# A change to a kernel

A Trainium2 kernel in Tile. Each change is traced through the code before it is run; then its result is given, and at the end why.

## The inputs

From the reference program:

~~~python
D_MODEL = 1024
BATCH = 1
SEQ = 512
DEPTH = 1
D_MIX = D_MODEL
ATT_WIDTH = D_MIX // 2
SSM_WIDTH = D_MIX - ATT_WIDTH
ATT_HEAD_DIM = 64
ATT_V_DIM = 2 * ATT_HEAD_DIM
ATT_HEADS = ATT_WIDTH // ATT_V_DIM
Q_BLOCK = 128
SSM_GROUP = 16
SSM_GROUPS = SSM_WIDTH // SSM_GROUP
SSM_STATE = 64
DT_MIN = 1e-3
DT_MAX = 1e-1
D_FF = 2816
D_IN = 3 * ATT_WIDTH + SSM_WIDTH
EPS = 1e-6
kernel_name = "hybrid_diffattn_s5_macaron_layer"
~~~

The reference program's inputs, by name, type and shape:

~~~text
x: float32 [1, 512, 1024]
ff1_pre_g: float32 [1, 1024]
ff1_w_gate: float32 [1, 1024, 2816]
ff1_w_up: float32 [1, 1024, 2816]
ff1_w_down: float32 [1, 2816, 1024]
ff1_post_g: float32 [1, 1024]
mix_pre_g: float32 [1, 1024]
w_in: float32 [1, 1024, 2048]
lambda_q1: float32 [1, 64]
lambda_k1: float32 [1, 64]
lambda_q2: float32 [1, 64]
lambda_k2: float32 [1, 64]
attn_subln_g: float32 [1, 128]
ssm_a_re: float32 [1, 32, 64]
ssm_a_im: float32 [1, 32, 64]
ssm_log_dt: float32 [1, 32]
ssm_b_re: float32 [1, 32, 64, 16]
ssm_b_im: float32 [1, 32, 64, 16]
ssm_c_re: float32 [1, 32, 16, 64]
ssm_c_im: float32 [1, 32, 16, 64]
ssm_d: float32 [1, 512]
ssm_w_glu: float32 [1, 512, 512]
ssm_b_glu: float32 [1, 512]
ssm_norm_g: float32 [1, 512]
w_out: float32 [1, 1024, 1024]
mix_post_g: float32 [1, 1024]
ff2_pre_g: float32 [1, 1024]
ff2_w_gate: float32 [1, 1024, 2816]
ff2_w_up: float32 [1, 1024, 2816]
ff2_w_down: float32 [1, 2816, 1024]
ff2_post_g: float32 [1, 1024]
~~~

## The kernel

This version passes the check below.

~~~python
from contextlib import ExitStack
import concourse.bass as bass
import concourse.tile as tile
from concourse import mybir
from concourse.masks import make_causal_mask, make_identity
from concourse._compat import with_exitstack
F32 = mybir.dt.float32
F32R = mybir.dt.float32r
BF16 = mybir.dt.bfloat16
I32 = mybir.dt.int32
AF = mybir.ActivationFunctionType
ALU = mybir.AluOpType
AX = mybir.AxisListType
P = 128
SEQ, DM, FF = 512, 1024, 2816
NT = SEQ // P
KD = DM // P
NF = FF // P
HEADS, HD, VD = 4, 64, 128
GROUPS, STATE, CH = 32, 64, 16
SW = GROUPS * CH
GP = GROUPS // 2
TC = 8
NC = SEQ // TC
EPS = 1e-6
LAM_INIT = 0.2
MASK = -1e30
STEPS = 3
PSLOTS = 8
@with_exitstack
def hybrid_layer(
    ctx: ExitStack,
    tc: tile.TileContext,
    x, ff1_pre_g, ff1_w_gate, ff1_w_up, ff1_w_down, ff1_post_g,
    mix_pre_g, w_in, lambda_q1, lambda_k1, lambda_q2, lambda_k2, attn_subln_g,
    ssm_a_re, ssm_a_im, ssm_log_dt, ssm_b_re, ssm_b_im, ssm_c_re, ssm_c_im,
    ssm_d, ssm_w_glu, ssm_b_glu, ssm_norm_g, w_out, mix_post_g,
    ff2_pre_g, ff2_w_gate, ff2_w_up, ff2_w_down, ff2_post_g,
    out,
):
    nc = tc.nc
    act, dve, pool, pe, sp = nc.scalar, nc.vector, nc.gpsimd, nc.tensor, nc.sync
    const = ctx.enter_context(tc.tile_pool(name="const", bufs=1))
    ring = ctx.enter_context(tc.tile_pool(name="ring", bufs=4))
    heap = ctx.enter_context(tc.tile_pool(name="heap", bufs=15))
    gains = ctx.enter_context(tc.tile_pool(name="gains", bufs=2))
    tmp = ctx.enter_context(tc.tile_pool(name="tmp", bufs=6))
    small = ctx.enter_context(tc.tile_pool(name="small", bufs=1))
    psum = ctx.enter_context(tc.tile_pool(name="psum", bufs=4, space=bass.MemoryType.PSUM))
    dram = ctx.enter_context(tc.tile_pool(name="dram", bufs=1, space=bass.MemoryType.DRAM))
    def page(shape, dtype=F32, name="page"):
        return heap.tile(shape, dtype, tag="page", name=name)
    def scratch(shape, dtype=F32, name="scratch"):
        return tmp.tile(shape, dtype, tag="scratch", name=name)
    def tiny(n, name="tiny", bufs=None, dtype=F32):
        return small.tile([P, n], dtype, tag=f"{name}{n}", name=name, bufs=bufs)
    def bank(tag="m", name="bank"):
        return psum.tile([P, 512], F32, tag=tag, name=name)
    ident = const.tile([P, P], F32, name="ident")
    make_identity(nc, ident)
    identb = const.tile([P, P], BF16, name="identb")
    pool.tensor_copy(identb, ident)
    cmask = const.tile([P, P], BF16, name="cmask")
    make_causal_mask(nc, cmask, MASK)
    mhalf = const.tile([P, 1], F32, name="mhalf")
    pool.memset(mhalf, -0.5)
    x_sb = [const.tile([P, DM], F32, name=f"x{t}") for t in range(NT)]
    for t in range(NT):
        act.dma_start(out=x_sb[t], in_=x[0, t * P:(t + 1) * P, :])
    def gain_row(g, n, name):
        tl = gains.tile([P, n], F32, tag="gain", name=name)
        pool.dma_start(out=tl, in_=g[0:1, 0:n].broadcast_to([P, n]))
        return tl
    def split(raw, wh, wl):
        act.copy(wh, raw)
        dve.tensor_tensor(wl, raw, wh.bitcast(F32), ALU.subtract)
    def weights(src, shape):
        raw = ring.tile(shape, F32, tag="raw", name="raw", bufs=3)
        sp.dma_start(out=raw, in_=src)
        wh = ring.tile(shape, F32R, tag="wh", name="wh")
        wl = ring.tile(shape, F32R, tag="wl", name="wl")
        split(raw, wh, wl)
        return wh, wl
    def mm3(ps, a, b, start, stop):
        pe.matmul(ps, a[0], b[0], start=start, stop=False)
        pe.matmul(ps, a[0], b[1], start=False, stop=False)
        pe.matmul(ps, a[1], b[0], start=False, stop=stop)
    def rsqrt_of(parts, eps):
        r = tiny(1, "rinv", bufs=8)
        if len(parts) == 2:
            s = tiny(1, "ssum", bufs=8)
            pool.tensor_tensor(s, parts[0], parts[1], ALU.add)
        else:
            s = parts[0]
        pool.tensor_scalar(r, s, eps, None, ALU.add)
        pool.tensor_tensor(r, r, mhalf, ALU.pow)
        return r
    def sum_sq(src, scale):
        junk = scratch(list(src.shape), BF16, "junk")
        s = tiny(1, "ss", bufs=12)
        act.activation(junk, src, AF.Square, scale=scale, accum_out=s)
        return s
    class Normed:
        def __init__(self, gain):
            self.g = gain_row(gain, DM, "pre_g")
            self.hi = [page([P, 4, SEQ], F32R, "xn_hi") for _ in range(2)]
            self.lo = [page([P, 4, SEQ], F32R, "xn_lo") for _ in range(2)]
        def tile(self, t):
            xt = x_sb[t]
            ss = [sum_sq(xt[:, h * 512:(h + 1) * 512], 1.0 / 32) for h in range(2)]
            r = rsqrt_of(ss, EPS)
            for h in range(2):
                xs = scratch([P, 512], F32, "xs")
                cs = slice(h * 512, (h + 1) * 512)
                dve.scalar_tensor_tensor(xs, xt[:, cs], r, self.g[:, cs], ALU.mult, ALU.mult)
                ps = bank(name="ps_xn")
                for k in range(4):
                    pe.transpose(ps[:, k * P:(k + 1) * P], xs[:, k * P:(k + 1) * P], ident)
                pv = ps.rearrange("p (k t) -> p k t", k=4)
                hi = self.hi[h][:, :, t * P:(t + 1) * P]
                act.copy(hi, pv)
                dve.tensor_tensor(self.lo[h][:, :, t * P:(t + 1) * P], pv, hi.bitcast(F32), ALU.subtract)
        def get(self, k, a=0, b=SEQ):
            return self.hi[k // 4][:, k % 4, a:b], self.lo[k // 4][:, k % 4, a:b]
    def col_weights(w, c0):
        return weights(w[0, :, c0:c0 + P].rearrange("(k p) c -> p k c", p=P), [P, KD, P])
    def col_mm(ps, w, xn, a, b):
        for k in range(KD):
            mm3(ps[:, a:b], (w[0][:, k, :], w[1][:, k, :]), xn.get(k, a, b), k == 0, k == KD - 1)
    def row_products(lhs, w, nf, c0, last, done, hooks={}):
        acc = [bank("acc", "acc") for _ in range(NT)]
        units = {}
        def rhs(f):
            if f // 2 not in units:
                src = w[0, (f // 2) * 256:(f // 2) * 256 + 256, c0:c0 + 512]
                units[f // 2] = weights(src.rearrange("(f p) c -> p f c", p=P), [P, 2, 512])
            u = units[f // 2]
            return u[0][:, f % 2, :], u[1][:, f % 2, :]
        def step(f, t):
            hi, lo = lhs(f)
            ts = slice(t * P, (t + 1) * P)
            mm3(acc[t], (hi[:, ts], lo[:, ts]), rhs(f), f == 0, f == nf - 1)
        for f in range(nf - last):
            for t in range(NT):
                step(f, t)
            if f in hooks:
                hooks[f]()
        for t in range(NT):
            for f in range(nf - last, nf):
                step(f, t)
            done(t, acc[t])
    def out_block(lhs, w, nf, last, gain, half, finished, hooks={}):
        g = gain_row(gain, DM, "post_g")
        keep = page([P, NT, 512], F32, "half0")
        ss0 = {}
        sc, eps = (1.0 / 16, 4 * EPS) if half else (1.0 / 32, EPS)
        def done0(t, ps):
            ss0[t] = sum_sq(ps, sc)
            dve.tensor_tensor(keep[:, t, :], ps, g[:, 0:512], ALU.mult)
        def done1(t, ps):
            ss1 = sum_sq(ps, sc)
            r = rsqrt_of([ss0[t], ss1], eps)
            h1 = scratch([P, 512], F32, "h1")
            dve.tensor_tensor(h1, ps, g[:, 512:1024], ALU.mult)
            dve.scalar_tensor_tensor(x_sb[t][:, 0:512], keep[:, t, :], r, x_sb[t][:, 0:512], ALU.mult, ALU.add)
            dve.scalar_tensor_tensor(x_sb[t][:, 512:1024], h1, r, x_sb[t][:, 512:1024], ALU.mult, ALU.add)
            finished(t)
        row_products(lhs, w, nf, 0, last, done0)
        row_products(lhs, w, nf, 512, last, done1, hooks)
    def gate_up(xn, w_gate, w_up, tick=None):
        h = {}
        def finish(f, ps_g, ps_u):
            if f % 2 == 0:
                h[f // 2] = page([P, 2, 2, SEQ], F32R, "h")
            sg = scratch([P, SEQ], F32, "sg")
            act.activation(sg, ps_g, AF.Silu)
            hf = scratch([P, SEQ], F32, "hf")
            dve.tensor_tensor(hf, sg, ps_u, ALU.mult)
            hi, lo = h[f // 2][:, f % 2, 0, :], h[f // 2][:, f % 2, 1, :]
            act.copy(hi, hf)
            dve.tensor_tensor(lo, hf, hi.bitcast(F32), ALU.subtract)
        lead = 2
        first = []
        for f in range(lead):
            for w in (w_gate, w_up):
                first.append((bank("acc", "ps_gu"), col_weights(w, f * P)))
        for a, b in ((0, 256), (256, 512)):
            for ps, wu in first:
                col_mm(ps, wu, xn, a, b)
        for f in range(lead):
            finish(f, first[2 * f][0], first[2 * f + 1][0])
        for f in range(lead, NF):
            pair = []
            for w in (w_gate, w_up):
                ps = bank("acc", "ps_gu")
                col_mm(ps, col_weights(w, f * P), xn, 0, SEQ)
                pair.append(ps)
                if tick:
                    tick()
            finish(f, *pair)
        return lambda f: (h[f // 2][:, f % 2, 0, :], h[f // 2][:, f % 2, 1, :])
    def horner(z, coefs, n, name):
        acc = tiny(n, name)
        dve.tensor_scalar(acc, z, coefs[0], coefs[1], ALU.mult, ALU.add)
        for c in coefs[2:]:
            dve.tensor_tensor(acc, acc, z, ALU.mult)
            dve.tensor_scalar(acc, acc, c, None, ALU.add)
        return acc
    MAGIC = 12582912.0
    def round_to_int(z, scale, n):
        k = tiny(n, "rk")
        dve.tensor_scalar(k, z, scale, None, ALU.mult)
        dve.tensor_scalar(k, k, MAGIC, None, ALU.add)
        dve.tensor_scalar(k, k, MAGIC, None, ALU.subtract)
        return k
    def reduced(z, k, parts, n):
        r = tiny(n, "rr")
        src = z
        for c in parts:
            dve.scalar_tensor_tensor(r, k, -c, src, ALU.mult, ALU.add)
            src = r
        return r
    def exp_rows(o, z, n):
        y = tiny(n, "ey")
        dve.tensor_scalar(y, z, 175.0, -174.0, ALU.min, ALU.max)
        dve.tensor_scalar(y, y, 0.5, None, ALU.mult)
        k = round_to_int(y, 1.4426950408889634, n)
        r = reduced(y, k, (0.693359375, -2.12194440e-4), n)
        p = horner(r, (1.9875691500e-4, 1.3981999507e-3, 8.3334519073e-3, 4.1665795894e-2,
                       1.6666665459e-1, 5.0000001201e-1), n, "ep")
        dve.tensor_tensor(p, p, r, ALU.mult)
        dve.tensor_tensor(p, p, r, ALU.mult)
        dve.tensor_tensor(p, p, r, ALU.add)
        dve.tensor_scalar(p, p, 1.0, None, ALU.add)
        ki = tiny(n, "eki", dtype=I32)
        dve.tensor_scalar(k, k, 127.0, None, ALU.add)
        dve.tensor_copy(ki, k)
        dve.tensor_single_scalar(ki, ki, 23, ALU.logical_shift_left)
        dve.tensor_tensor(p, p, ki.bitcast(F32), ALU.mult)
        dve.tensor_tensor(o, p, p, ALU.mult)
    def sincos_rows(s_out, c_out, z, n):
        k = round_to_int(z, 0.6366197723675814, n)
        r = reduced(z, k, (1.5703125, 4.837512969970703125e-4, 7.5497899548918821e-8), n)
        z2 = tiny(n, "z2")
        dve.tensor_tensor(z2, r, r, ALU.mult)
        s = horner(z2, (-1.9515295891e-4, 8.3321608736e-3, -1.6666654611e-1), n, "sp")
        dve.tensor_tensor(s, s, z2, ALU.mult)
        dve.tensor_tensor(s, s, r, ALU.mult)
        dve.tensor_tensor(s, s, r, ALU.add)
        c = horner(z2, (2.443315711809948e-5, -1.388731625493765e-3, 4.166664568298827e-2), n, "cp")
        dve.tensor_tensor(c, c, z2, ALU.mult)
        dve.tensor_scalar(c, c, -0.5, None, ALU.add)
        dve.tensor_tensor(c, c, z2, ALU.mult)
        dve.tensor_scalar(c, c, 1.0, None, ALU.add)
        ki = tiny(n, "ski", bufs=2, dtype=I32)
        dve.tensor_copy(ki, k)
        kn = tiny(n, "ski", bufs=2, dtype=I32)
        dve.tensor_single_scalar(kn, ki, 1, ALU.add)
        def bits(src, b, scale, add):
            m = tiny(n, "skm", bufs=1, dtype=I32)
            dve.tensor_single_scalar(m, src, b, ALU.bitwise_and)
            f = tiny(n, "skf", bufs=4)
            dve.tensor_copy(f, m)
            dve.tensor_scalar(f, f, scale, add, ALU.mult, ALU.add)
            return f
        odd = bits(ki, 1, 1.0, 0.0)
        even = bits(ki, 1, -1.0, 1.0)
        ssign = bits(ki, 2, -1.0, 1.0)
        csign = bits(kn, 2, -1.0, 1.0)
        for dst, a, b, sg in ((s_out, s, c, ssign), (c_out, c, s, csign)):
            t1 = tiny(n, "st", bufs=2)
            t2 = tiny(n, "st", bufs=2)
            dve.tensor_tensor(t1, a, even, ALU.mult)
            dve.tensor_tensor(t2, b, odd, ALU.mult)
            dve.tensor_tensor(t1, t1, t2, ALU.add)
            dve.tensor_tensor(dst, t1, sg, ALU.mult)
    def cmul_rows(o, a, b):
        t = tiny(2 * GP, "cm_t").rearrange("p (r g) -> p r g", r=2)
        u = tiny(2 * GP, "cm_u").rearrange("p (r g) -> p r g", r=2)
        dve.tensor_tensor(t, a, b[:, 0:1, :].broadcast_to([P, 2, GP]), ALU.mult)
        dve.tensor_tensor(u, a, b[:, 1:2, :].broadcast_to([P, 2, GP]), ALU.mult)
        dve.tensor_tensor(o[:, 0, :], t[:, 0, :], u[:, 1, :], ALU.subtract)
        dve.tensor_tensor(o[:, 1, :], t[:, 1, :], u[:, 0, :], ALU.add)
    def cmul_wide(o_re, o_im, a_re, a_im, f, g0, ng, inner):
        fr = f[:, 0, g0:g0 + ng].unsqueeze(2).broadcast_to([P, ng, inner])
        fi = f[:, 1, g0:g0 + ng].unsqueeze(2).broadcast_to([P, ng, inner])
        t = [pslot([P, ng, inner], F32, "cw") for _ in range(2)]
        dve.tensor_tensor(t[0], a_re, fr, ALU.mult)
        pool.tensor_tensor(t[1], a_im, fi, ALU.mult)
        dve.tensor_tensor(o_re, t[0], t[1], ALU.subtract)
        t = [pslot([P, ng, inner], F32, "cw") for _ in range(2)]
        dve.tensor_tensor(t[0], a_re, fi, ALU.mult)
        pool.tensor_tensor(t[1], a_im, fr, ALU.mult)
        dve.tensor_tensor(o_im, t[0], t[1], ALU.add)
    class Ssm:
        pass
    S = Ssm()
    slots = []
    def pslot(shape, dtype=F32, name=""):
        if not slots:
            for _ in range(PSLOTS // 4):
                pg = page([P, 4, 512], F32, "pslots")
                slots.extend(pg[:, j, :] for j in range(4))
        sl = slots[len(slots) and pslot.n % len(slots)]
        pslot.n += 1
        n = 1
        for d in shape[1:]:
            n *= d
        sl = sl[0:shape[0], 0:n]
        if len(shape) == 3:
            sl = sl.rearrange("p (a b) -> p a b", a=shape[1])
        if len(shape) == 4:
            sl = sl.rearrange("p (a b c) -> p a b c", a=shape[1], b=shape[2])
        return sl
    pslot.n = 0
    def ssm_small():
        rows = pslot([GP, 3, P], F32, "ssm_rows")
        sp.dma_start(out=rows[:, 0, :], in_=ssm_a_re[0].rearrange("(g two) p -> g (two p)", two=2))
        sp.dma_start(out=rows[:, 1, :], in_=ssm_a_im[0].rearrange("(g two) p -> g (two p)", two=2))
        ldt = const.tile([GP, 2], F32, name="ldt")
        sp.dma_start(out=ldt, in_=ssm_log_dt[0].rearrange("(g two) -> g two", two=2))
        dve.tensor_copy(rows[:, 2, :].rearrange("g (two p) -> g two p", two=2),
                        ldt.unsqueeze(2).broadcast_to([GP, 2, STATE]))
        lamv = pslot([P, 4, HD], F32, "lamv")
        for i, v in enumerate((lambda_q1, lambda_k1, lambda_q2, lambda_k2)):
            pool.dma_start(out=lamv[:, i, :], in_=v[0:1, :].broadcast_to([P, HD]))
        ps = bank(name="ps_par")
        for i in range(3):
            pe.transpose(ps[:, i * GP:(i + 1) * GP], rows[:, i, :], ident[0:GP, 0:GP])
        yield
        lam = const.tile([P, 2, GP], F32, name="lam")
        dve.tensor_copy(lam, ps[:, 0:2 * GP].rearrange("p (r g) -> p r g", r=2))
        args = const.tile([P, GP + 2], F32, name="exp_args")
        dve.tensor_copy(args[:, 0:GP], ps[:, 2 * GP:3 * GP])
        lp = pslot([P, 2, HD], F32, "lamp")
        dve.tensor_tensor(lp, lamv[:, 0:4:2, :], lamv[:, 1:4:2, :], ALU.mult)
        dve.tensor_reduce(args[:, GP:GP + 2], lp, AX.X, ALU.add)
        ex = const.tile([P, GP + 2], F32, name="exp_vals")
        yield
        exp_rows(ex, args, GP + 2)
        yield
        dt = ex[:, 0:GP]
        S.coef = const.tile([P, 2], F32, name="coef")
        pool.memset(S.coef[:, 0:1], 1.0)
        dve.tensor_tensor(S.coef[:, 1:2], ex[:, GP + 1:GP + 2], ex[:, GP:GP + 1], ALU.subtract)
        dve.tensor_scalar(S.coef[:, 1:2], S.coef[:, 1:2], -LAM_INIT, None, ALU.add)
        zr, zi = tiny(GP, "zr"), tiny(GP, "zi")
        dve.tensor_tensor(zr, lam[:, 0, :], dt, ALU.mult)
        dve.tensor_tensor(zi, lam[:, 1, :], dt, ALU.mult)
        mag = const.tile([P, GP], F32, name="mag")
        exp_rows(mag, zr, GP)
        yield
        ph = [const.tile([P, 2, GP], F32, name=f"phase{i}") for i in range(10)]
        sincos_rows(ph[0][:, 1, :], ph[0][:, 0, :], zi, GP)
        yield
        a = [const.tile([P, 2, GP], F32, name=f"a{i}") for i in range(3)]
        dve.tensor_tensor(a[0], ph[0], mag.unsqueeze(1).broadcast_to([P, 2, GP]), ALU.mult)
        for i in range(2):
            cmul_rows(a[i + 1], a[i], a[i])
        for i in range(9):
            cmul_rows(ph[i + 1], ph[i], ph[i])
        yield
        r8 = const.tile([P, GP], F32, name="r8")
        dve.tensor_tensor(r8, mag, mag, ALU.mult)
        dve.tensor_tensor(r8, r8, r8, ALU.mult)
        dve.tensor_tensor(r8, r8, r8, ALU.mult)
        den = tiny(GP, "den")
        d2 = tiny(GP, "d2")
        dve.tensor_tensor(den, lam[:, 0, :], lam[:, 0, :], ALU.mult)
        dve.tensor_tensor(d2, lam[:, 1, :], lam[:, 1, :], ALU.mult)
        dve.tensor_tensor(den, den, d2, ALU.add)
        dve.reciprocal(den, den)
        num = const.tile([P, 2, GP], F32, name="num")
        dve.tensor_copy(num, a[0])
        dve.tensor_scalar(num[:, 0, :], num[:, 0, :], -1.0, None, ALU.add)
        cl = const.tile([P, 2, GP], F32, name="conj_lam")
        dve.tensor_tensor(cl, lam, den.unsqueeze(1).broadcast_to([P, 2, GP]), ALU.mult)
        dve.tensor_scalar(cl[:, 1, :], cl[:, 1, :], -1.0, None, ALU.mult)
        fac = const.tile([P, 2, GP], F32, name="bfac")
        cmul_rows(fac, num, cl)
        yield
        S.a, S.ph, S.r8, S.fac = a, ph, r8, fac
        drow = pslot([GROUPS, CH], F32, "drow")
        sp.dma_start(out=drow, in_=ssm_d[0].rearrange("(g h) -> g h", h=CH))
        psd = bank(name="ps_d")
        pe.transpose(psd[0:CH, 0:GROUPS], drow, ident[0:GROUPS, 0:GROUPS])
        dcol = const.tile([CH, GROUPS], F32, name="dcol")
        dve.tensor_copy(dcol, psd[0:CH, 0:GROUPS])
        S.dcol = dcol
    def ssm_tables():
        cs = page([P, 2, GP, NC], F32, "phases")
        pool.memset(cs[:, 0, :, 0:1], 1.0)
        pool.memset(cs[:, 1, :, 0:1], 0.0)
        n = 1
        i = 3
        while n < NC:
            for g0 in range(0, GP, 8):
                gs = slice(g0, g0 + 8)
                cmul_wide(cs[:, 0, gs, n:2 * n], cs[:, 1, gs, n:2 * n],
                          cs[:, 0, gs, 0:n], cs[:, 1, gs, 0:n], S.ph[i], g0, 8, n)
                yield
            n *= 2
            i += 1
        S.cs_d = dram.tile([P, 2 * GP * NC], F32, name="cs_d")
        S.im_d = dram.tile([P, 4, 1024], F32, name="im_d")
        S.om_d = dram.tile([P, 4, 1024], F32, name="om_d")
        sp.dma_start(out=S.cs_d, in_=cs.rearrange("p r g c -> p (r g c)"))
        bt = pslot([P, 2, GP, CH], F32, "bt")
        sp.dma_start(out=bt[:, 0], in_=ssm_b_re[0].rearrange("(g two) p h -> (two p) g h", two=2))
        sp.dma_start(out=bt[:, 1], in_=ssm_b_im[0].rearrange("(g two) p h -> (two p) g h", two=2))
        prep = page([P, 4, 512], F32, "prep")
        bb = prep[:, 0, :].rearrange("p (r g h) -> p r g h", r=2, g=GP)
        c0 = prep[:, 1, :].rearrange("p (r g h) -> p r g h", r=2, g=GP)
        b2 = prep[:, 2, :].rearrange("p (g h) -> p g h", h=CH)
        c2 = prep[:, 3, :].rearrange("p (g h) -> p g h", h=CH)
        cmul_wide(bb[:, 0], bb[:, 1], bt[:, 0], bt[:, 1], S.fac, 0, GP, CH)
        yield
        for ri, c in enumerate((ssm_c_re, ssm_c_im)):
            ct = pslot([P, 4, 2, STATE], F32, "ct")
            for dup in range(2):
                sp.dma_start(out=ct[:, :, dup, :], in_=c[0].rearrange("(q g) h p -> (g h) q p", q=4))
            psc = bank(name="ps_c")
            for q in range(4):
                pe.transpose(psc[:, q * P:(q + 1) * P], ct[:, q].rearrange("p d s -> p (d s)"), ident)
            pv = psc.rearrange("p (g two h) -> p two g h", two=2, h=CH)
            for two in range(2):
                rows = slice(two * 64, two * 64 + 64)
                dve.tensor_copy(c0[rows, ri], pv[rows, two])
            yield
        for two in range(2):
            rows = slice(two * 64, two * 64 + 64)
            dve.tensor_copy(b2[0:64, two::2, :], bb[rows, 0])
            dve.tensor_copy(b2[64:128, two::2, :], bb[rows, 1])
            dve.tensor_copy(c2[0:64, two::2, :], c0[rows, 0])
            dve.tensor_scalar(c2[64:128, two::2, :], c0[rows, 1], -1.0, None, ALU.mult)
        S.prep = (bb, b2, c0, c2)
        S.kd = kd = dram.tile([CH, GROUPS, 112 + P], F32, name="kd")
        zt = pslot([CH, 112], F32, "zt")
        pool.memset(zt, 0.0)
        for q in range(4):
            sp.dma_start(out=kd[:, q * 8:q * 8 + 8, 0:112], in_=zt.unsqueeze(1).broadcast_to([CH, 8, 112]))
    def ssm_maps(blk):
        if True:
            bb, b2, c0, c2 = S.prep
            kd = S.kd
            g0 = blk * 4
            itca = page([P, 2, 2, 4, TC, CH], F32, "itca")
            it = itca[:, 0]
            dve.tensor_copy(it[:, :, :, 7, :], bb[:, :, g0:g0 + 4, :])
            m, i = 1, 0
            while m < TC:
                iv = it.rearrange("p r g t h -> p r g (t h)")
                src = slice((TC - m) * CH, TC * CH)
                dst = slice((TC - 2 * m) * CH, (TC - m) * CH)
                cmul_wide(iv[:, 0, :, dst], iv[:, 1, :, dst], iv[:, 0, :, src], iv[:, 1, :, src],
                          S.a[i], g0, 4, m * CH)
                yield
                m *= 2
                i += 1
            imom = page([P, 2, 1024], F32, "imom")
            imv = imom[:, 0, :].rearrange("p (r g s) -> p r g s", r=2, g=4)
            for ri in range(2):
                ps = bank(name="ps_it")
                for g in range(4):
                    pe.transpose(ps[:, g * P:(g + 1) * P], it[:, ri, g].rearrange("p t h -> p (t h)"), ident)
                act.copy(imv[:, ri], ps.rearrange("p (g s) -> p g s", g=4))
                yield
            ca = itca[:, 1]
            cv = ca.rearrange("p r g t h -> p r g (t h)")
            cmul_wide(ca[:, 0, :, 0, :], ca[:, 1, :, 0, :], c0[:, 0, g0:g0 + 4, :], c0[:, 1, g0:g0 + 4, :],
                      S.a[0], g0, 4, CH)
            yield
            m, i = 1, 0
            while m < TC:
                src = slice(0, m * CH)
                dst = slice(m * CH, 2 * m * CH)
                cmul_wide(cv[:, 0, :, dst], cv[:, 1, :, dst], cv[:, 0, :, src], cv[:, 1, :, src],
                          S.a[i], g0, 4, m * CH)
                yield
                m *= 2
                i += 1
            om = imom[:, 1, :].rearrange("p (g s) -> p g s", g=8)
            for two in range(2):
                rows = slice(two * 64, two * 64 + 64)
                dve.tensor_copy(om[0:64, two::2, :], cv[rows, 0])
                dve.tensor_scalar(om[64:128, two::2, :], cv[rows, 1], -1.0, None, ALU.mult)
            yield
            for q in range(2):
                ksb = pslot([CH, 4, P], F32, "ksb")
                gs = slice(blk * 8 + q * 4, blk * 8 + q * 4 + 4)
                ps = bank(name="ps_k")
                for g in range(4):
                    gg = blk * 8 + q * 4 + g
                    pe.matmul(ps[0:CH, g * P:g * P + CH], b2[:, gg, :], c2[:, gg, :],
                              start=(g == 0), stop=False, skip_group_check=True)
                    pe.matmul(ps[0:CH, g * P + CH:(g + 1) * P], b2[:, gg, :], om[:, q * 4 + g, 0:112],
                              start=False, stop=(g == 3), skip_group_check=True)
                act.copy(ksb, ps[0:CH].rearrange("p (g s) -> p g s", g=4))
                dd = pslot([CH, 4, CH], F32, "dd")
                pool.tensor_tensor(dd, S.dcol[:, gs].unsqueeze(2).broadcast_to([CH, 4, CH]),
                                   ident[0:CH, 0:CH].unsqueeze(1).broadcast_to([CH, 4, CH]), ALU.mult)
                pool.tensor_tensor(ksb[:, :, 0:CH], ksb[:, :, 0:CH], dd, ALU.add)
                sp.dma_start(out=kd[:, gs, 112:112 + P], in_=ksb)
                yield
            sp.dma_start(out=S.im_d[:, blk, :], in_=imom[:, 0, :])
            sp.dma_start(out=S.om_d[:, blk, :], in_=imom[:, 1, :])
    def ssm_parameters():
        yield from ssm_small()
        yield from ssm_tables()
        for blk in range(4):
            yield from ssm_maps(blk)
    def ssm_load_states():
        S.cs = page([P, 2, GP, NC], F32, "phases")
        sp.dma_start(out=S.cs.rearrange("p r g c -> p (r g c)"), in_=S.cs_d)
        S.im = []
        for j in range(2):
            t = page([P, 2, 1024], F32, "im")
            sp.dma_start(out=t, in_=S.im_d[:, 2 * j:2 * j + 2, :])
            S.im += [t[:, 0], t[:, 1]]
    def ssm_load_outputs():
        S.mm, S.om = [], []
        for j in range(2):
            t = page([P, 2, 1024], F32, "om")
            sp.dma_start(out=t, in_=S.om_d[:, 2 * j:2 * j + 2, :])
            S.om += [t[:, 0], t[:, 1]]
            t = page([P, 2, 1024], F32, "mm")
            tv = t.rearrange("p b (g s) -> p (b g) s", s=P)
            for tau in range(TC):
                sp.dma_start(out=tv[tau * CH:(tau + 1) * CH],
                             in_=S.kd[:, j * 16:j * 16 + 16, 112 - 16 * tau:240 - 16 * tau])
            S.mm += [t[:, 0], t[:, 1]]
    ud = dram.tile([SW, SEQ], F32, name="ud")
    def ssm_project(xn):
        units = [(bank("acc", "ps_u"), col_weights(w_in, 1536 + j * P)) for j in range(4)]
        for a, b in ((0, 256), (256, 512)):
            for ps, wu in units:
                col_mm(ps, wu, xn, a, b)
        for j, (ps, _) in enumerate(units):
            ut = scratch([P, TC, NC], F32, "ut")
            act.copy(ut, ps.rearrange("p (c t) -> p t c", t=TC))
            act.dma_start(out=ud[j * P:(j + 1) * P, :], in_=ut.rearrange("p t c -> p (t c)"))
        S.u = page([P, GROUPS, NC], F32, "u")
        for hf in range(2):
            src = ud[hf * 256:(hf + 1) * 256, :].rearrange("(g h) (t c) -> t h g c", h=CH, t=TC)
            for tau in range(TC):
                sp.dma_start(out=S.u[tau * CH:(tau + 1) * CH, hf * 16:hf * 16 + 16, :], in_=src[tau])
        S.g = page([P, 4, SW], F32, "g")
        S.x = {}
    def ssm_states(blk):
        imv = S.im[blk].rearrange("p (r g s) -> p r g s", r=2, g=4)
        ps = bank(name="ps_s")
        pv = ps.rearrange("p (r gc) -> p r gc", r=2)
        for g in range(4):
            for two in range(2):
                for ri in range(2):
                    pe.matmul(pv[two * 64:two * 64 + 64, ri, g * NC:(g + 1) * NC],
                              imv[:, ri, g, two * 64:two * 64 + 64], S.u[:, blk * 8 + g * 2 + two, :],
                              start=True, stop=True, skip_group_check=True)
        gs = slice(blk * 4, blk * 4 + 4)
        cos = S.cs[:, 0, gs, :].rearrange("p g c -> p (g c)").unsqueeze(1).broadcast_to([P, 2, 256])
        sin = S.cs[:, 1, gs, :].rearrange("p g c -> p (g c)").unsqueeze(1).broadcast_to([P, 2, 256])
        tcos = scratch([P, 2, 256], F32, "tcos")
        tsin = scratch([P, 2, 256], F32, "tsin")
        dve.tensor_tensor(tcos, pv, cos, ALU.mult)
        dve.tensor_tensor(tsin, pv, sin, ALU.mult)
        z = scratch([P, 2, 256], F32, "z")
        pool.tensor_tensor(z[:, 0], tcos[:, 0], tsin[:, 1], ALU.add)
        pool.tensor_tensor(z[:, 1], tcos[:, 1], tsin[:, 0], ALU.subtract)
        w = scratch([P, 2, 256], F32, "w")
        for ri in range(2):
            for g in range(4):
                cs = slice(g * NC, (g + 1) * NC)
                dve.tensor_tensor_scan(w[:, ri, cs], S.r8[:, blk * 4 + g:blk * 4 + g + 1].broadcast_to([P, NC]),
                                       z[:, ri, cs], 0.0, ALU.mult, ALU.add)
        wcos = scratch([P, 2, 256], F32, "wcos")
        wsin = scratch([P, 2, 256], F32, "wsin")
        dve.tensor_tensor(wcos, w, cos, ALU.mult)
        pool.tensor_tensor(wsin, w, sin, ALU.mult)
        xt = scratch([P, 8, NC], F32, "xt")
        pool.memset(xt[:, :, 0:1], 0.0)
        v = lambda tl, ri, rows: tl[rows, ri, :].rearrange("p (g c) -> p g c", g=4)[:, :, 0:NC - 1]
        for two in range(2):
            rows = slice(two * 64, two * 64 + 64)
            dve.tensor_tensor(xt[0:64, two::2, 1:NC], v(wcos, 0, rows), v(wsin, 1, rows), ALU.subtract)
            dve.tensor_tensor(xt[64:128, two::2, 1:NC], v(wcos, 1, rows), v(wsin, 0, rows), ALU.add)
        S.x[blk] = xt
    def ssm_outputs(blk):
        mm = S.mm[blk].rearrange("p (g i par h) -> p g par i h", g=8, i=4, par=2)
        om = S.om[blk].rearrange("p (g i par h) -> p g par i h", g=8, i=4, par=2)
        ps = bank(name="ps_y")
        for par in range(2):
            for g in range(8):
                o = ps[par * 64:par * 64 + 64, g * 64:(g + 1) * 64]
                pe.matmul(o, S.u[:, blk * 8 + g, :], mm[:, g, par], start=(g == 0), stop=False, skip_group_check=True)
                pe.matmul(o, S.x[blk][:, g, :], om[:, g, par], start=False, stop=(g == 7), skip_group_check=True)
        act.activation(S.g[:, :, blk * P:(blk + 1) * P].rearrange("p i (g h) -> p i g h", h=CH),
                       ps.rearrange("p (g i h) -> p i g h", g=8, i=4), AF.Gelu_apprx_tanh)
    def glu_init():
        S.wg = [weights(ssm_w_glu[0, j * 256:(j + 1) * 256, :].rearrange("(k p) c -> p k c", p=P), [P, 2, SW])
                for j in range(2)]
        S.bias = gain_row(ssm_b_glu, SW, "b_glu")
        S.ng = gain_row(ssm_norm_g, SW, "norm_g")
        S.o = [page([P, 4, SEQ], F32R, "o_ssm") for _ in range(2)]
    def glu(i):
        gi = S.g[:, i, :]
        ps = bank(name="ps_gt")
        for k in range(4):
            pe.transpose(ps[:, k * P:(k + 1) * P], gi[:, k * P:(k + 1) * P], ident)
        gh = scratch([P, 512], F32R, "gh")
        gl = scratch([P, 512], F32R, "gl")
        split(ps, gh, gl)
        pz = bank(name="ps_z")
        for k in range(4):
            ks = slice(k * P, (k + 1) * P)
            mm3(pz, (gh[:, ks], gl[:, ks]), (S.wg[k // 2][0][:, k % 2, :], S.wg[k // 2][1][:, k % 2, :]),
                k == 0, k == 3)
        zt = scratch([P, 512], F32, "zt2")
        dve.tensor_tensor(zt, pz, S.bias, ALU.add)
        th = scratch([P, 512], F32, "th")
        act.activation(th, zt, AF.Tanh, scale=0.5)
        og = scratch([P, 512], F32, "og")
        dve.scalar_tensor_tensor(og, th, 1.0, gi, ALU.add, ALU.mult)
        ss = sum_sq(og, 0.5 / (512.0 ** 0.5))
        r = rsqrt_of([ss], EPS)
        rh = tiny(1, "rh", bufs=4)
        pool.tensor_scalar(rh, r, 0.5, None, ALU.mult)
        dve.scalar_tensor_tensor(og, og, rh, S.ng, ALU.mult, ALU.mult)
        po = bank(name="ps_os")
        for k in range(4):
            pe.transpose(po[:, k * P:(k + 1) * P], og[:, k * P:(k + 1) * P], ident)
        pv = po.rearrange("p (k par c) -> p k par c", k=4, par=2)
        for par in range(2):
            hi = S.o[0][:, :, 2 * i + par::TC]
            act.copy(hi, pv[:, :, par, :])
            dve.tensor_tensor(S.o[1][:, :, 2 * i + par::TC], pv[:, :, par, :], hi.bitcast(F32), ALU.subtract)
    A = Ssm()
    def att_values(xn):
        A.v = page([P, NT, HEADS * VD], F32, "v")
        row_products(xn.get, w_in, KD, 1024, 2, lambda t, ps: act.copy(A.v[:, t, :], ps))
        A.sub = const.tile([P, VD], F32, name="subln")
        pool.dma_start(out=A.sub, in_=attn_subln_g[0:1, :].broadcast_to([P, VD]))
        dve.tensor_scalar(A.sub, A.sub, 1.0 - LAM_INIT, None, ALU.mult)
        A.o = []
    def att_project(h, xn):
        qk = page([P, 3, SEQ], F32, "qk")
        ps = bank("acc", "ps_q")
        col_mm(ps, col_weights(w_in, h * P), xn, 0, SEQ)
        pool.memset(qk[64:128, 0, :], 0.0)
        pool.memset(qk[0:64, 1, :], 0.0)
        act.mul(qk[0:64, 0, :], ps[0:64], HD ** -0.5)
        act.mul(qk[64:128, 1, :], ps[64:128], HD ** -0.5)
        ps = bank("acc", "ps_k2")
        col_mm(ps, col_weights(w_in, 512 + h * P), xn, 0, SEQ)
        act.copy(qk[:, 2, :], ps)
        return qk
    def attend(h, qk):
        if h % 2 == 0:
            A.o.append(page([P, 2, 2, SEQ], F32R, "o_att"))
        po = bank("acc", "ps_o")
        for i in range(NT):
            n = (i + 1) * P
            pr, ssum = [], tiny(2, "psum", bufs=4)
            for c in range(2):
                ps = bank(name="ps_sc")
                pe.matmul(ps[:, 0:n], qk[:, c, i * P:(i + 1) * P], qk[:, 2, 0:n], start=True, stop=False)
                pe.matmul(ps[:, i * P:n], identb, cmask, start=False, stop=True)
                mx = tiny(1, "mx", bufs=8)
                dve.tensor_reduce(mx, ps[:, 0:n], AX.X, ALU.max, negate=True)
                p = scratch([P, SEQ], F32, "p")
                act.activation(p[:, 0:n], ps[:, 0:n], AF.Exp, bias=mx, accum_out=ssum[:, c:c + 1])
                pr.append(p)
            rc = tiny(2, "rc", bufs=4)
            dve.reciprocal(rc, ssum)
            dve.tensor_tensor(rc, rc, S.coef, ALU.mult)
            dve.tensor_scalar(pr[0][:, 0:n], pr[0][:, 0:n], rc[:, 0:1], None, ALU.mult)
            dve.scalar_tensor_tensor(pr[0][:, 0:n], pr[1][:, 0:n], rc[:, 1:2], pr[0][:, 0:n], ALU.mult, ALU.add)
            pt = bank(name="ps_at")
            for kb in range(i + 1):
                pe.transpose(pt[:, kb * P:(kb + 1) * P], pr[0][:, kb * P:(kb + 1) * P], ident)
            at = scratch([P, SEQ], F32, "at")
            act.copy(at[:, 0:n], pt[:, 0:n])
            os = slice(i * VD, (i + 1) * VD)
            for kb in range(i + 1):
                pe.matmul(po[:, os], at[:, kb * P:(kb + 1) * P], A.v[:, kb, h * VD:(h + 1) * VD],
                          start=(kb == 0), stop=(kb == i), skip_group_check=True)
            ss = sum_sq(po[:, os], 1.0 / (VD ** 0.5))
            r = rsqrt_of([ss], EPS)
            on = scratch([P, VD], F32, "on")
            dve.scalar_tensor_tensor(on, po[:, os], r, A.sub, ALU.mult, ALU.mult)
            pq = bank(name="ps_ot")
            pe.transpose(pq[:, 0:P], on, ident)
            hi = A.o[h // 2][:, h % 2, 0, i * P:(i + 1) * P]
            act.copy(hi, pq[:, 0:P])
            dve.tensor_tensor(A.o[h // 2][:, h % 2, 1, i * P:(i + 1) * P], pq[:, 0:P], hi.bitcast(F32), ALU.subtract)
    xn = Normed(ff1_pre_g)
    for t in range(NT):
        xn.tile(t)
    background = ssm_parameters()
    def tick():
        for _ in range(STEPS):
            next(background, None)
    lhs = gate_up(xn, ff1_w_gate, ff1_w_up, tick)
    for _ in background:
        pass
    def next_norm(gain):
        box = {}
        def fin(t):
            if "n" not in box:
                box["n"] = Normed(gain)
            box["n"].tile(t)
        return box, fin
    box, fin = next_norm(mix_pre_g)
    out_block(lhs, ff1_w_down, NF, 6, ff1_post_g, True, fin, {1: ssm_load_states, 13: ssm_load_outputs})
    xn = box["n"]
    ssm_project(xn)
    for b in range(4):
        ssm_states(b)
    att_values(xn)
    for b in range(4):
        ssm_outputs(b)
    qk = {0: att_project(0, xn)}
    glu_init()
    for i in range(4):
        glu(i)
    qk[1] = att_project(1, xn)
    attend(0, qk[0])
    qk[2] = att_project(2, xn)
    attend(1, qk[1])
    qk[3] = att_project(3, xn)
    attend(2, qk[2])
    attend(3, qk[3])
    def mixed(f):
        if f < 4:
            return S.o[0][:, f, :], S.o[1][:, f, :]
        f -= 4
        return A.o[f // 2][:, f % 2, 0, :], A.o[f // 2][:, f % 2, 1, :]
    class WOut:
        def __getitem__(self, idx):
            b, rows, cols = idx
            r0 = (rows.start + 512) % 1024
            return w_out[b, r0:r0 + 256, cols]
    box, fin = next_norm(ff2_pre_g)
    out_block(mixed, WOut(), 8, 4, mix_post_g, False, fin)
    xn = box["n"]
    lhs = gate_up(xn, ff2_w_gate, ff2_w_up)
    def store(t):
        act.dma_start(out=out[0, t * P:(t + 1) * P, :], in_=x_sb[t])
    out_block(lhs, ff2_w_down, NF, 6, ff2_post_g, True, store)
_INS = [
    "x", "ff1_pre_g", "ff1_w_gate", "ff1_w_up", "ff1_w_down", "ff1_post_g",
    "mix_pre_g", "w_in", "lambda_q1", "lambda_k1", "lambda_q2", "lambda_k2", "attn_subln_g",
    "ssm_a_re", "ssm_a_im", "ssm_log_dt", "ssm_b_re", "ssm_b_im", "ssm_c_re", "ssm_c_im",
    "ssm_d", "ssm_w_glu", "ssm_b_glu", "ssm_norm_g", "w_out", "mix_post_g",
    "ff2_pre_g", "ff2_w_gate", "ff2_w_up", "ff2_w_down", "ff2_post_g",
]
_OUTS = [((1, 512, 1024), "float32")]
def kernel(**inputs):
    import numpy as _np
    import concourse.bacc as _bacc
    import concourse.tile as _tile
    from concourse import mybir as _mybir
    from concourse.bass_utils import run_bass_kernel_spmd as _run
    nc = _bacc.Bacc("TRN2", target_bir_lowering=False, num_devices=1)
    arrays, args = {}, []
    for name in _INS:
        a = _np.ascontiguousarray(inputs[name])
        arrays[f"in_{name}_dram"] = a
        args.append(nc.dram_tensor(f"in_{name}_dram", a.shape, _mybir.dt.from_np(a.dtype), kind="ExternalInput").ap())
    for i, (shape, dtype) in enumerate(_OUTS):
        dt = _mybir.dt.from_np(_np.dtype(dtype))
        args.append(nc.dram_tensor(f"out_{i}_dram", shape, dt, kind="ExternalOutput").ap())
    with _tile.TileContext(nc) as tc:
        hybrid_layer(tc, *args)
    r = _run(nc, [arrays], core_ids=[0])
    got = tuple(r.results[0][f"out_{i}_dram"] for i in range(len(_OUTS)))
    return got[0]
~~~

## The check

Each version is built for the chip and then run in the instruction-level simulator with its race detector on. The run must end, and the outputs must be finite and agree with the reference within bounds. A version can fail by a data race, a semaphore race, a deadlock, NaN or inf, wrong values, a read of memory that it has not written, or a refusal by the build. The simulator fills memory that was never written with NaN and refuses most reads of bytes that still belong to an earlier tile. Tile gives a tile its slot at its first write; tiles of one tag take their slots in the order in which the code first writes them, while other ready work may be reordered; a deadlock over slots is found when the kernel is built. The race detector takes semaphore waits and drains, with what follows from them, as order. Queue order serves between TensorE's matmuls and transposes, except in the row-tile case below; on another engine it does not order a compute instruction's write after an earlier compute instruction's read, whatever the distance. It also counts as data races, when nothing orders them, two engines on one PSUM bank and 32-partition quadrant, reads included; two matmuls from different row tiles of one tiling mode into one bank and quadrant; and two Pool instructions in which different Q7 cores both read or both write the same 16 partitions, the cores being counted from each operand's start partition. A wait on an engine's compute instruction covers its earlier compute instructions. Most reads of SBUF or PSUM bytes last written under another tensor's name are refused, padding included.

## Change 1, to the kernel above

~~~diff
--- before.py
+++ after.py
@@ -25,7 +25,7 @@
 EPS = 1e-6
 LAM_INIT = 0.2
 MASK = -1e30
-STEPS = 3
+SHARE = 1.5
 PSLOTS = 8
 @with_exitstack
 def hybrid_layer(
@@ -327,7 +327,7 @@
         ps = bank(name="ps_par")
         for i in range(3):
             pe.transpose(ps[:, i * GP:(i + 1) * GP], rows[:, i, :], ident[0:GP, 0:GP])
-        yield
+        yield 0.8
         lam = const.tile([P, 2, GP], F32, name="lam")
         dve.tensor_copy(lam, ps[:, 0:2 * GP].rearrange("p (r g) -> p r g", r=2))
         args = const.tile([P, GP + 2], F32, name="exp_args")
@@ -336,9 +336,9 @@
         dve.tensor_tensor(lp, lamv[:, 0:4:2, :], lamv[:, 1:4:2, :], ALU.mult)
         dve.tensor_reduce(args[:, GP:GP + 2], lp, AX.X, ALU.add)
         ex = const.tile([P, GP + 2], F32, name="exp_vals")
-        yield
+        yield 0.8
         exp_rows(ex, args, GP + 2)
-        yield
+        yield 2.5
         dt = ex[:, 0:GP]
         S.coef = const.tile([P, 2], F32, name="coef")
         pool.memset(S.coef[:, 0:1], 1.0)
@@ -349,17 +349,17 @@
         dve.tensor_tensor(zi, lam[:, 1, :], dt, ALU.mult)
         mag = const.tile([P, GP], F32, name="mag")
         exp_rows(mag, zr, GP)
-        yield
+        yield 2.5
         ph = [const.tile([P, 2, GP], F32, name=f"phase{i}") for i in range(10)]
         sincos_rows(ph[0][:, 1, :], ph[0][:, 0, :], zi, GP)
-        yield
+        yield 4.5
         a = [const.tile([P, 2, GP], F32, name=f"a{i}") for i in range(3)]
         dve.tensor_tensor(a[0], ph[0], mag.unsqueeze(1).broadcast_to([P, 2, GP]), ALU.mult)
         for i in range(2):
             cmul_rows(a[i + 1], a[i], a[i])
         for i in range(9):
             cmul_rows(ph[i + 1], ph[i], ph[i])
-        yield
+            yield 0.4
         r8 = const.tile([P, GP], F32, name="r8")
         dve.tensor_tensor(r8, mag, mag, ALU.mult)
         dve.tensor_tensor(r8, r8, r8, ALU.mult)
@@ -378,7 +378,7 @@
         dve.tensor_scalar(cl[:, 1, :], cl[:, 1, :], -1.0, None, ALU.mult)
         fac = const.tile([P, 2, GP], F32, name="bfac")
         cmul_rows(fac, num, cl)
-        yield
+        yield 0.8
         S.a, S.ph, S.r8, S.fac = a, ph, r8, fac
         drow = pslot([GROUPS, CH], F32, "drow")
         sp.dma_start(out=drow, in_=ssm_d[0].rearrange("(g h) -> g h", h=CH))
@@ -398,7 +398,7 @@
                 gs = slice(g0, g0 + 8)
                 cmul_wide(cs[:, 0, gs, n:2 * n], cs[:, 1, gs, n:2 * n],
                           cs[:, 0, gs, 0:n], cs[:, 1, gs, 0:n], S.ph[i], g0, 8, n)
-                yield
+                yield 0.4 + 0.0043 * 8 * n
             n *= 2
             i += 1
         S.cs_d = dram.tile([P, 2 * GP * NC], F32, name="cs_d")
@@ -414,7 +414,7 @@
         b2 = prep[:, 2, :].rearrange("p (g h) -> p g h", h=CH)
         c2 = prep[:, 3, :].rearrange("p (g h) -> p g h", h=CH)
         cmul_wide(bb[:, 0], bb[:, 1], bt[:, 0], bt[:, 1], S.fac, 0, GP, CH)
-        yield
+        yield 0.8
         for ri, c in enumerate((ssm_c_re, ssm_c_im)):
             ct = pslot([P, 4, 2, STATE], F32, "ct")
             for dup in range(2):
@@ -426,7 +426,7 @@
             for two in range(2):
                 rows = slice(two * 64, two * 64 + 64)
                 dve.tensor_copy(c0[rows, ri], pv[rows, two])
-            yield
+            yield 0.8
         for two in range(2):
             rows = slice(two * 64, two * 64 + 64)
             dve.tensor_copy(b2[0:64, two::2, :], bb[rows, 0])
@@ -454,7 +454,7 @@
                 dst = slice((TC - 2 * m) * CH, (TC - m) * CH)
                 cmul_wide(iv[:, 0, :, dst], iv[:, 1, :, dst], iv[:, 0, :, src], iv[:, 1, :, src],
                           S.a[i], g0, 4, m * CH)
-                yield
+                yield 0.4 + 0.0043 * 4 * m * CH
                 m *= 2
                 i += 1
             imom = page([P, 2, 1024], F32, "imom")
@@ -464,19 +464,19 @@
                 for g in range(4):
                     pe.transpose(ps[:, g * P:(g + 1) * P], it[:, ri, g].rearrange("p t h -> p (t h)"), ident)
                 act.copy(imv[:, ri], ps.rearrange("p (g s) -> p g s", g=4))
-                yield
+                yield 0.8
             ca = itca[:, 1]
             cv = ca.rearrange("p r g t h -> p r g (t h)")
             cmul_wide(ca[:, 0, :, 0, :], ca[:, 1, :, 0, :], c0[:, 0, g0:g0 + 4, :], c0[:, 1, g0:g0 + 4, :],
                       S.a[0], g0, 4, CH)
-            yield
+            yield 0.8
             m, i = 1, 0
             while m < TC:
                 src = slice(0, m * CH)
                 dst = slice(m * CH, 2 * m * CH)
                 cmul_wide(cv[:, 0, :, dst], cv[:, 1, :, dst], cv[:, 0, :, src], cv[:, 1, :, src],
                           S.a[i], g0, 4, m * CH)
-                yield
+                yield 0.4 + 0.0043 * 4 * m * CH
                 m *= 2
                 i += 1
             om = imom[:, 1, :].rearrange("p (g s) -> p g s", g=8)
@@ -484,7 +484,7 @@
                 rows = slice(two * 64, two * 64 + 64)
                 dve.tensor_copy(om[0:64, two::2, :], cv[rows, 0])
                 dve.tensor_scalar(om[64:128, two::2, :], cv[rows, 1], -1.0, None, ALU.mult)
-            yield
+            yield 0.8
             for q in range(2):
                 ksb = pslot([CH, 4, P], F32, "ksb")
                 gs = slice(blk * 8 + q * 4, blk * 8 + q * 4 + 4)
@@ -501,7 +501,7 @@
                                    ident[0:CH, 0:CH].unsqueeze(1).broadcast_to([CH, 4, CH]), ALU.mult)
                 pool.tensor_tensor(ksb[:, :, 0:CH], ksb[:, :, 0:CH], dd, ALU.add)
                 sp.dma_start(out=kd[:, gs, 112:112 + P], in_=ksb)
-                yield
+                yield 0.8
             sp.dma_start(out=S.im_d[:, blk, :], in_=imom[:, 0, :])
             sp.dma_start(out=S.om_d[:, blk, :], in_=imom[:, 1, :])
     def ssm_parameters():
@@ -696,9 +696,14 @@
     for t in range(NT):
         xn.tile(t)
     background = ssm_parameters()
+    credit = [0.0]
     def tick():
-        for _ in range(STEPS):
-            next(background, None)
+        credit[0] += SHARE
+        while credit[0] > 0:
+            cost = next(background, None)
+            if cost is None:
+                break
+            credit[0] -= cost
     lhs = gate_up(xn, ff1_w_gate, ff1_w_up, tick)
     for _ in background:
         pass
~~~

### Trace

1. Hunks in order.
- Constants: `STEPS = 3` becomes `SHARE = 1.5`.
- `ssm_small`: bare yields now carry costs. The yield after the nine `cmul_rows(ph[i + 1], ...)` calls moves inside the loop.
- `ssm_tables` and `ssm_maps`: each yield carries a cost, some depending on `n` or `m`.
- `tick()`: adds 1.5 to `credit[0]` and runs generator steps while credit is positive.

No instruction, operand or shape is altered. What moves is the place of the SSM preparation among the instructions of the first `gate_up`, and so the order of first writes in tag `page` (15 slots), with bank tag `m` also touched.

2. Does the generator still behave under `tick`? Every yield in `ssm_small`, `ssm_tables` and `ssm_maps` now has a number, so `cost is None` means exhaustion only. `yield from` passes the numbers through. The drain loop `for _ in background: pass` finishes any remainder before `out_block`. The yield inside the `ph` loop separates calls that use `cm_t` and `cm_u` (one buffer each); `gate_up` does not touch those tags. This closes.

3. How far does the background reach?
- `ssm_small` costs 0.8 + 0.8 + 2.5 + 2.5 + 4.5 + 9·0.4 + 0.8 = 15.5.
- `ssm_tables`: two steps per n over n = 1, 2, 4, 8, 16, 32 give 2·(6·0.4 + 0.0344·63) = 9.134. Three steps of 0.8 bring the cumulative total to 27.034.
- Each block: 3.1264 for `it`, 1.6 for the two `imom` transposes, 0.8, 3.1264 for `ca`, 0.8, 1.6, which is 11.053.
- The whole is 71.25.

`gate_up` ticks twice for each f = 2..21, which is 40 ticks and 60 credit. So the background spans all of `gate_up`, with block 3 left to the drain. Before the change there were 7 + 15 + 4·12 = 70 steps at three a tick, so it ended at tick 24, during f = 13.

4. Which pages live long? `Normed` holds 4 (`hi`, `lo`, two each), read by every `col_mm` up to the second one of f = 21. `pslot` holds 2, used until block 3. `prep` holds 1, read by block 3. `phases` is released after its DMA to `cs_d`. Each block holds `itca` and `imom`. `h` needs one page for each even f, 11 in all, kept until `out_block`.

In the earlier version, h[6] is first written by `finish(12)`, after tick 22, when block 3 already has both of its pages. The live set is 4+2+1+2+6 = 15, so h[6] waits for block 3, which needs no new page. Block 3 then frees 5 pages, exactly enough for h[6]..h[10]. The pool is full to the last slot there, which agrees with the constant 15.

5. By hand with the new pacing. `finish(f)` follows tick 2(f−1). A step runs at tick k if the cost already spent is below 1.5k.
- Block 0 starts at 27.034. Its `it` steps end at 30.161, so the next step writes its `imom`, at tick 21 (31.5) at the latest.
- Tick 22 gives 33, and steps run through 33.236. Then `finish(12)` first writes h[6].

Live pages: xn 4, pslots 2, prep 1, itca0 and imom0 2, h[0]..h[5] 6, which is 15. h[6] must wait. Can it be served? The rest of block 0 (the remaining `ca`, `om`, `ksb`, the two DMAs of `imom`) first-writes no page. It can be scheduled around the waiting copy and then frees two pages. Meanwhile `hf` of f = 12 and 13 hold two of six `scratch` slots. h[6] is served.

6. What follows h[6] in order? Block 0 ends at 38.087. At tick 26 the credit is 39, so the next step runs. It issues block 0's last DMAs and then `dve.tensor_copy(it[:, :, :, 7, :], ...)`, the first write of itca1. Costs run 38.762, then 39.713, and the tick stops. `finish(14)` comes next and first-writes h[7]. Tick 27 (40.5) runs only the m = 4 step, to 41.214. Tick 28 (42) enters the `imom` step, where `act.copy(imv[:, ri], ...)` first-writes imom1. The order is h[6], itca1, h[7], imom1.

7. The two pages freed by block 0 go to h[6] and itca1. Live now: xn 4, pslots 2, prep 1, h[0]..h[6] 7, itca1 1, total 15. h[7] has no slot. Can itca1 be released? Its readers include the transposes copied into imom1 and the copies from `cv` into `om`, which is a view of imom1. imom1's first write must follow h[7]'s. So itca1 waits on h[7].

8. Can xn be released by running the projections ahead without h[7]? Each `finish` needs `sg` then `hf` in tag `scratch` (6 slots), and `hf` is held until its copy into `h`. With h[7] blocked, hf14 to hf18 hold five slots and sg19 takes the sixth, so hf19 cannot be written. `ps_u` of f = 19 therefore stays in tag `acc` (4 banks). The next banks go to g20, u20 and g21, filling four, and u21 has none. The last `col_mm`, for f = 21's `ps_u`, cannot run, and it reads all eight k of xn, hence all four pages. xn is never released. An escape by one bank is missing.

9. Could any other page come free? `pslots` and `prep` need block 3, which comes after imom1. h[0]..h[6] are read by `out_block`, whose accumulations must use later h pages to finish. The `phases` page was already released and counted out. So h[7] waits on itca1 or xn, and both wait on h[7].

10. Remaining places. PSUM tag `m` is used by the background alone during `gate_up`, each bank being evacuated by its own step. DRAM tiles `cs_d`, `im_d`, `om_d` and `kd` are still written before the `ssm_load_*` hooks because of the drain. No new race or unwritten read follows from the reordering.

11. Weighing: values and synchronisation are unaffected. The slower pacing makes blocks 1 to 3 need pages while `h` fills the heap, and the cycle h[7] → itca1 → imom1 → h[7] follows from the first-write order, with xn locked by `scratch` and `acc`. The forecast is a slot deadlock, found when the kernel is built.

Verdict before the run: it deadlocks (chance of passing: 4 in 100).

### Result

The version deadlocked.

~~~text
DeadlockException: Deadlock detected!
Tile b_glu_4217 (needed by I-4218, InstDMACopy from kernel.py::72) is waiting for a slot of tag 'gain' of pool 'gains' (bufs=2); all of that tag's slots are held by post_g_2562, pre_g_3235.
Tile h_1823 (needed by I-1828, InstTensorCopy from kernel.py::180) is waiting for a slot of tag 'page' of pool 'heap' (bufs=15); all of that tag's slots are held by h_1047, h_1252, h_1432, h_1628, h_443, h_570, h_817, itca_1809, prep_1376, pslots_487, pslots_488, xn_hi_103, xn_hi_104, xn_lo_105, xn_lo_106.
Tile hf_2282 (needed by I-2283, InstTensorTensor from kernel.py::178) is waiting for a slot of tag 'scratch' of pool 'tmp' (bufs=6); all of that tag's slots are held by hf_1826, hf_1907, hf_2000, hf_2091, hf_2195, sg_2280.
Tile ps_gu_2408 (needed by I-2415, InstMatmult from kernel.py::85) is waiting for a slot of tag 'acc' of pool 'psum' (bufs=4); all of that tag's slots are held by ps_gu_2237, ps_gu_2286, ps_gu_2329, ps_gu_2373.
Tile wh_2661 (needed by I-2663, InstTensorCopy from kernel.py::75) is waiting for a slot of tag 'wh' (without tag= or offset=, a tile's tag is its name) of pool 'ring' (bufs=4); all of that tag's slots are held by wh_2411, wh_2571, wh_2601, wh_2631.
Tile raw_2749 (needed by I-2750, InstDMACopy from kernel.py::79) is waiting for a slot of tag 'raw' (without tag= or offset=, a tile's tag is its name) of pool 'ring' (bufs=3); all of that tag's slots are held by raw_2659, raw_2689, raw_2719.
If the tiles on a line above must be live at the same time, raise bufs= for their tag or give some of them another tag.
  line 777, in kernel: with _tile.TileContext(nc) as tc:
~~~

## Trying a fix

Steps 6 to 8 found it: h_1823 is h[7], itca_1809 is block 1's page, and hf_2282 and ps_gu_2408 are the projections that cannot run ahead. `SHARE = 1.5` sets it off. Block 3's `imom` must precede h[6], so `SHARE` needs more than 63.32/22, or 2.88.

~~~diff
--- before.py
+++ after.py
@@ -26,5 +26,5 @@
 LAM_INIT = 0.2
 MASK = -1e30
-SHARE = 1.5
+SHARE = 3.0
 PSLOTS = 8
 @with_exitstack
~~~

Tick 22 now brings 66 of credit, so block 3's `imom` is first written before h[6]. Live pages are then 4+2+1+2+6 = 15, and the rest of block 3 needs none; it frees five for h[6] to h[10]. Earlier blocks also write both pages before h[4] and h[5]. The background ends at tick 24, as 71.25 is below 72. The risk is the full heap, which the passing version had too. Chance of passing: 93 in 100.

The patched version passed the check.

The run confirms that the order of first writes at `SHARE = 3.0` builds and passes; the patched version was not run on a chip. It cures the fault, but "must precede h[6]" is false: that order is sufficient. By hand, and not run, another order also escapes: block 1 writes both pages before h[6], block 2 writes none before h[7], and block 3's `imom` comes before h[10]. While block 2's `itca` waits, only `hf` of f = 16 to 20 and the `sg` of f = 21 hold `scratch`, so the last `col_mm` gets its bank and `xn` frees four pages. Also, `hf_2282` is a product in `finish`, no projection. The patch gives up the lower share, so the preparation again ends at tick 24. A value between 1.5 and 3.0 is another candidate.

## Why change 1 failed

Tiles of one tag are first written in code order, as the check states, so a waiting tile bars every later first write of its tag, even one whose work would free the slot. Before the change, three steps a tick put the first writes of block 3's `itca` and `imom` ahead of h[6]. The waiting `h` then depended on work that needed no new page.

On a chip. The build stops while the instructions are being ordered, so no program exists and nothing reaches a chip.

The trace in hindsight. Steps 5 to 9 decided it, and they hold. Step 10 is false on "each bank being evacuated by its own step": `ps_par` is filled before the first yield of `ssm_small` and copied to `lam` and `args` after it. With four banks in tag `m` this does no harm. The failing version never reached the simulator, so it does not test step 10's finding of no new race or unwritten read; the patched version, with the same yields and `tick`, agrees with step 2 and with that finding, at its own pacing.

To carry over. When a change re-paces a generator that allocates from a shared full tag, list first writes in code order tick by tick, and check that every waiting tile can get a slot through work that needs no later first write of that tag and that fits in the slots of the other tags.
